# A change to a kernel

A Trainium2 kernel in raw Bass. Each change is traced through the code before it is run; then its result is given, and at the end why.

## The inputs

From the reference program:

~~~python
D_MODEL = 1024
BATCH = 1
SEQ = 256
DEPTH = 1
DEC_BATCH = 8
DEC_SEQ = 8
PAST_LEN = 2048
PAGE_SIZE = 128
MIX_WIDTH = D_MODEL
A_WIDTH = MIX_WIDTH // 2
A_HEADS = 4
A_HEAD_DIM = A_WIDTH // A_HEADS
CHUNK = 128
B_WIDTH = MIX_WIDTH - A_WIDTH
SSD_HEAD_DIM = 64
SSD_HEADS = B_WIDTH // SSD_HEAD_DIM
SSD_GROUPS = 2
HEADS_PER_GROUP = SSD_HEADS // SSD_GROUPS
SSD_STATE = 128
CONV_K = 4
CONV_DIM = B_WIDTH + 2 * SSD_GROUPS * SSD_STATE
IN_DIM = 2 * A_WIDTH + B_WIDTH + CONV_DIM + SSD_HEADS
N_EXPERTS = 32
TOP_K = 4
D_FF = D_MODEL
SWIGLU_LIMIT = 7.0
SWIGLU_ALPHA = 1.702
EXPERT_BLOCK = 128
EPS = 1e-6
kernel_name = 'hymba_gmlp_ssd_moe_adaln_step'
~~~

The reference program's inputs, by name, type and shape:

~~~text
x_prompt: float32 [1, 256, 1024]
x_sample: float32 [8, 8, 1024]
c_prompt: float32 [1, 1024]
c_sample: float32 [8, 1024]
state_ssm: float32 [1, 8, 8, 64, 128]
state_conv: float32 [1, 8, 3, 1024]
w_ada: float32 [1, 1024, 6144]
b_ada: float32 [1, 6144]
g_mix: float32 [1, 1024]
w_in: float32 [1, 1024, 2568]
g_v_a: float32 [1, 512]
w_spatial: float32 [1, 4, 128, 128]
b_spatial: float32 [1, 4, 128]
g_out_a: float32 [1, 512]
conv_w: float32 [1, 4, 1024]
conv_b: float32 [1, 1024]
dt_bias: float32 [1, 8]
a_log: float32 [1, 8]
d_skip: float32 [1, 8]
g_out_b: float32 [1, 512]
w_out: float32 [1, 1024, 1024]
g_ffn: float32 [1, 1024]
w_router: float32 [1, 1024, 32]
b_router: float32 [1, 32]
w_gate: float32 [1, 32, 1024, 1024]
b_gate: float32 [1, 32, 1024]
w_up: float32 [1, 32, 1024, 1024]
b_up: float32 [1, 32, 1024]
w_down: float32 [1, 32, 1024, 1024]
b_down: float32 [1, 32, 1024]
g_final: float32 [1024]
~~~

## The kernel

This version passes the check below. Parts that the changes do not touch are left out, as marked.

~~~python
from contextlib import ExitStack
import numpy as np
import concourse.bass as bass
from concourse import mybir
ALU = mybir.AluOpType
ACT = mybir.ActivationFunctionType
AX = mybir.AxisListType
F32 = mybir.dt.float32
I32 = mybir.dt.int32
U32 = mybir.dt.uint32
P = 128
D = 1024
KC = D // P
# ... lines 14 to 16 left out
TS = NSEQ * SL
T = TP + TS
# ... lines 19 to 45 left out
LOAD = CHUNKS * D
# ... lines 47 to 50 left out
PAIRS = NE // 2
# ... lines 52 to 86 left out
    out, at = {}, 0
# ... lines 88 to 91 left out
VEC, VECW = layout([("c", KC * (1 + NSEQ)), ("b_ada", 48), ("g_mix", KC), ("g_ffn", KC), ("g_final", KC),
# ... lines 93 to 97 left out
CON, CONW = layout([("ones", P), ("ident", P), ("upto", P), ("after", P), ("before", P),
                    ("upto_s", TS), ("after_s", TS), ("seq", NSEQ), ("rep", TS), ("iota", WIDE), ("thr", PASSES), ("eidx", P),
                    ("inv", NE), ("inv2", 2 * NE), ("tie", NE), ("tie_col", 1), ("gather32", NE)])
CONF = CON["upto"][0]
def constants():
# ... lines 103 to 105 left out
    def put(name, a):
        at = CON[name][0]
        out[:a.shape[0], at:at + a.shape[1]] = a
    ks, ms = k[:TS], m[:, :TS]
    same = ks // SL == ms // SL
    put("upto", (k <= m).astype(np.float32))
    put("after", (k > m).astype(np.float32))
    put("ident", (k == m).astype(np.float32))
    put("ones", np.ones((P, P), np.float32))
# ... lines 115 to 123 left out
    for half in range(2):
        at = CON["inv2"][0]
# ... lines 126 to 144 left out
VB = (2, 4, 5)
ZB = (2, 4, 5)
UB = (5, 2, 3)
LB = (6, 0)
GB = 1
YB = (3, 3, 6)
SPATIAL = (1, 7, 6)
CATB_B = (0, 1, 6)
CATB_A = (7, 3, 0)
STATEB = (5, 2, 0, 1)
HALF_SEQ = NSEQ // 2
# ... lines 156 to 162 stand in the diff
    def __call__(self, ins):
        self.count = self.count + 1
        self.n += 1
        ins.then_inc(self.sem, 1)
        self.eng.wait_ge(self.sem, self.count)
def wait(eng, sem, count):
    if not (isinstance(count, int) and count <= 0):
        eng.wait_ge(sem, count)
def turns(engine_loop, body):
    even = max(UNEVEN) // UNROLL + 1
    for i in range(even):
# ... lines 174 to 177 left out
def further_pairs(engine, there, begin, body, again):
    with engine.If(there(engine, 0) == 1):
        begin()
        body(0)
        with engine.If(there(engine, 1) == 1):
            with engine.Fori(1, MORE_PAIRS) as i:
                with engine.If(there(engine, i) == 1):
                    body(i)
        again()
def build(nc, d, out):
    with ExitStack() as ctx:
        arena = ctx.enter_context(nc.sbuf_tensor("arena", [P, ARENA], F32))
        used = [0]
        def view(at, shape, rows=P):
            n = int(np.prod(shape))
            ap = arena[0:rows, at:at + n]
# ... lines 194 to 207 left out
        row, row_at = sb([ROWW])
        assert row_at == extra_at + LOAD - AW and ROW["g_v"] == (0, AW)
        extra = view(extra_at, [LOAD])
        con, _ = sb([CONW])
        xT, _ = sb([KC, T])
# ... lines 213 to 220 left out
        cat, cat_at = sb([NT, D])
        htok = cat[:, 0:2]
        htok_s = view(cat_at + 2 * D, [AW])
# ... lines 224 to 231 left out
        rstd = tiny([T])
        rtok = tiny([NT])
        eps = tiny([1])
# ... lines 235 to 255 left out
        at = moe_at
# ... lines 257 to 259 left out
        for name, shape in [("X", [D]), ("g", [D]), ("s", [D]), ("y", [D]), ("selT", [T]), ("selw", [NT, 2 * CAP]),
# ... lines 261 to 317 left out
        y_sq = view(ring_at + spare[0] * LOAD, [KC, T])
        y_fin = view(ring_at + spare[1] * LOAD, [KC, T])
        ps = ctx.enter_context(nc.psum_tensor("ps", [P, 8, 512], F32))
        block_sems = {}
        def sem(name):
            if name not in block_sems:
                block_sems[name] = ctx.enter_context(nc.semaphore(name))
            return block_sems[name]
        def vc(name, shape=None, rows=P):
            a, w = VEC[name]
            ap = vec[0:rows, a:a + w]
            return ap if shape is None else ap.rearrange("p (a b) -> p a b", a=shape)
        def cn(name, rows=P, width=None):
            a, w = CON[name]
            return con[0:rows, a:a + (width or w)]
        def rw(name, rows=P):
            a, w = ROW[name]
            return row[0:rows, a:a + w]
        def wide(ap, axis, n):
            shape = list(ap.shape)
            ap = ap.unsqueeze(axis)
            shape.insert(axis, n)
            return ap.to_broadcast(shape)
        conv_w = vc("conv_w", TAPS)
        conv_b = vc("conv_b")
        b_in, b_down = vc("b_in"), vc("b_down")
        bada = vc("b_ada", 6)
        w_router = vc("w_router", KC)
        w_dt = vec[:, VEC["w_dt"][0]:VEC["w_dt"][0] + (KC - 1) * H + 32]
        w_sp = vc("w_sp", AH)
        prev = vc("prev", KC * NSEQ)
# ... lines 349 to 352 left out
        def line_seq(m, first, n):
            return line[:, m, SEQ0:CONVW].rearrange("p (b w) -> p b w", w=PAD + SL)[:, :, first:first + n]
# ... lines 355 to 360 left out
        x_sq, meansq, var_ready, root_ready, xn_ready = (sem(n) for n in ("x_sq", "meansq", "var_ready", "root_ready", "xn_ready"))
# ... lines 362 to 389 left out
            sem(n) for n in ("soft_in", "soft_out", "place_mm", "oh_ready", "more_mm", "more_ready",
                             "place_read", "more_read", "flag_ready"))
        tables_read = sem("tables_read")
        sel_ready, selw_ready, pick_ready, x_mm, x_ready = (
            sem(n) for n in ("sel_ready", "selw_ready", "pick_ready", "x_mm", "x_ready"))
        g_ready, sig_ready, act_ready, a_tr, actT_ready, y_ready, selT_tr, selT_ready, comb_mm, comb_added = (
            sem(n) for n in ("g_ready", "sig_ready", "act_ready", "a_tr", "actT_ready", "y_ready", "selT_tr", "selT_ready",
                             "comb_mm", "comb_added"))
        half_mm, act_half, a_tr_half, actT_half, down_half, half_copied = (
            sem(n) for n in ("half_mm", "act_half", "a_tr_half", "actT_half", "down_half", "half_copied"))
        x2_ready, xs2_ready, f_sq, root_done, yfin = (
# ... lines 401 to 407 stand in the diff
        w_front = d["w_front"]
        w_exp = d["w_exp"]
        def split_landed(k):
            return front_landed[k - SPLIT]
        def split_count(q, k):
            return 16 * (len(range(k - SPLIT, NF, FS)) + q - (PAIRS - UNROLL) + 1)
        def pair_slots(i, j):
            at = i if isinstance(i, int) else STEADY
            return [exp_slot((at * UNROLL + j) * PER + k) for k in range(PER)]
        def pair_loads(i, j):
            if isinstance(i, int):
# ... lines 419 to 423 left out
        def chunk(slot, kk):
            return room(slot)[:, kk * D:(kk + 1) * D]
        def exp_source(k, e):
            return w_exp[bass.ds(e(k % 2), 1), k // 2].rearrange("e p n -> p (e n)")
        def there(eng, i):
# ... lines 429 to 433 left out
        yT = out["yT"].rearrange("(c p) t -> p c t", p=P)
        block = ctx.enter_context(nc.Block())
        @block.sync
        def _(sp):
            sp.dma_start(xT, d["xT"].rearrange("(c p) t -> p c t", p=P)).then_inc(ld_x, 16)
            sp.dma_start(vec[:, 0:VECF], d["vec"][:, 0:VECF]).then_inc(ld_first, 16)
            sp.dma_start(con[:, 0:CONF], d["con"][:, 0:CONF]).then_inc(ld_first, 16)
# ... lines 441 to 448 left out
            def load_split(k, e, slots):
                w = [exp_source(k + s, e) for s in range(2)]
                for part in range(2):
                    c = slice(part * LOAD // 2, (part + 1) * LOAD // 2)
# ... lines 453 to 455 left out
            for u in range(NF):
# ... lines 457 to 459 left out
                if u == FIRST["xbc"] + 1:
                    sp.dma_start(con[:, CONF:], d["con"][:, CONF:]).then_inc(ld_con, 16)
# ... lines 462 to 544 left out
                es = [sp.value_load(expert_i[0:1, bass.ds(at, 1)], min_val=0, max_val=NE - 1) for at in listed(sp, i)]
                for k in range(PER):
                    if isinstance(i, int) and i == 0 and k < RING:
                        sp.wait_ge(exp_used, PAIRS * PER)
                    else:
                        behind = RING if k >= RING or isinstance(i, int) else (PER - RING if k < PER - RING else PER)
                        sp.wait_ge(exp_used, i * PER + (PAIRS * PER + k - behind + 1))
                    load_unit(k, lambda s: es[s], SLOT[k % RING])
            def store_y(first, last, count):
                sp.wait_ge(yfin, count)
                sp.dma_start(yT[:, first:last], y_fin[:, first:last]).then_inc(st_y, 16)
            def stored():
# ... lines 557 to 566 stand in the diff
            sp.wait_ge(st_conv, 16)
        @block.tensor
        def _(pe):
            def mm(o, l, r, start=True, stop=True):
                return pe.matmul(o, l, r, start=start, stop=stop, skip_group_check=True)
            def landed(u):
                pe.wait_ge(front_landed[u % FS], 16 * (u // FS + 1))
            def unit(u, c=2):
                return front[:, u % FS, :].rearrange("p (c n) -> p c n", c=c)
            def keep_warm(bank, n):
                for _ in range(n):
                    mm(ps[:, bank, 0:256], cn("ones"), con[:, 0:256])
            def mean_square(bank):
                for k in range(KC):
                    last = mm(ps[:, bank, 0:T], cn("ones"), sq[:, k, :], k == 0, k == KC - 1)
                last.then_inc(meansq, 1)
# ... lines 583 to 595 left out
            def ada_turn(n, s, bank):
                pe.wait_ge(adat_ready, n + 1)
                for c in range(0, AW, P):
                    last = pe.transpose(ps[:, bank, c:c + P], adat[:, n % 2, c:c + P], cn("ident"))
# ... lines 600 to 649 left out
            mm(ps[0:TS, 2, 64:64 + AH], cn("rep", SL), vc("b_sp")[0:SL, :]).then_inc(rep_mm, 1)
            def project(name, t, bank):
                t0, n = TILES[t]
                for k in range(KC):
# ... lines 654 to 659 left out
                    else:
                        for q in range(2):
                            c = slice(q * 256, (q + 1) * 256)
# ... lines 663 to 698 left out
            def turn_cat(t, bank, first, done):
                n = TILES[t][1]
                for m in range(4):
                    last = pe.transpose(ps[:, bank, m * P:m * P + n], cat[0:n, t, (first + m) * P:(first + m + 1) * P],
                                        cn("ident", n, n))
                last.then_inc(done, 1)
            def add_states(b):
                if b >= 2:
                    pe.wait_ge(sn_copied, 2 * (b - 1))
                for g in range(G):
                    for half in range(2):
                        rows = slice(half * TS // 2, (half + 1) * TS // 2)
                        last = mm(ps[:, STATEB[2 * (b % 2) + half], g * 256:(g + 1) * 256],
                                  bmask[rows, g, half * HALF_SEQ + b, :], xw_sample[rows, g * 256:(g + 1) * 256])
                last.then_inc(sn_mm, 1)
            pe.wait_ge(xbc_ready, KC)
            for t, (t0, n) in enumerate(TILES):
# ... lines 716 to 719 left out
                for m in range(4):
                    pe.transpose(ps[0:n, x_bank, m * P:(m + 1) * P], xbcT[:, m, t0:t0 + n], cn("ident"))
                for g in range(G):
                    last = pe.transpose(ps[0:n, b_bank, g * P:(g + 1) * P], xbcT[:, 4 + g, t0:t0 + n], cn("ident"))
# ... lines 724 to 731 left out
            mm(ps[:, 3, 6 * H:7 * H], cn("ones"), dta[:, 1, :])
            mm(ps[:, 3, 64:64 + NSEQ * H].rearrange("p (b h) -> p b h", b=NSEQ), cn("ones", TS), dseq[0:TS]).then_inc(decay_mm, 1)
# ... lines 734 to 799 left out
            def turn_token(t, k, src):
                n = TILES[t][1]
                if t < 2:
                    return pe.transpose(ps[:, HTOK[t] + k // 4, (k % 4) * P:(k % 4 + 1) * P], src, cn("ident"))
                dst = ps[k // 4 * n:k // 4 * n + n, HTOK[t], (k % 4) * P:(k % 4 + 1) * P]
                return pe.transpose(dst, src, cn("ident")) if k < 4 else mm(dst, src, cn("ident"))
            def shift_terms():
# ... lines 807 to 811 left out
                for k in range(KC):
                    turn_token(0, k, ada[:, SH_F, k, 0:1].to_broadcast([P, P]))
# ... lines 814 to 821 left out
            for m in range(KC):
# ... lines 823 to 843 left out
                if m == 6:
                    pe.wait_ge(logT_ready, 1)
                    logits_by_token(rstd)
# ... lines 847 to 866 left out
            for t, (t0, n) in enumerate(TILES):
                for c in range(0, P, n):
                    for j in (0, KC - 1):
                        last = mm(ps[c:c + n, 4, t:t + 1], sq[:, j, t0:t0 + n], cn("ones", P, 1), (t, j) == (0, 0), j > 0)
            last.then_inc(meansq, 1)
# ... lines 872 to 878 left out
            for t, (t0, n) in enumerate(TILES):
                for s in range(t + 1):
                    for c in range(0, P, n):
                        last = mm(ps[c:c + n, 4, t * NE:(t + 1) * NE], cn("before" if s == t else "ones", n if s == t else P, n),
                                  picked[0:TILES[s][1], s, :], s == 0, s == t)
            for t, (t0, n) in enumerate(TILES):
                last = mm(ps[:, 4, NT * NE:(NT + 1) * NE], cn("ones", n), picked[0:n, t, :], t == 0, t == NT - 1)
# ... lines 886 to 889 left out
            def gather(q):
# ... lines 891 to 898 left out
                for k in range(KC // 2):
                    for h in range(2):
                        rows = slice(h * TS, (h + 1) * TS)
                        last = mm(ps[:, 6 + h, k * P:(k + 1) * P], htok_s[rows, k * P:(k + 1) * P],
                                  moe["sel"][rows, 2, :], False, True)
                last.then_inc(x_mm, 1)
            def turn_act():
                for k in range(KC):
                    last = pe.transpose(ps[:, k // 4, (k % 4) * P:(k % 4 + 1) * P], A[:, k, :], cn("ident"))
                last.then_inc(a_tr, 1)
            def tiles_of(widths):
                wa = widths[0]
                tile_w = CAP if wa == CAP else NARROW
                return wa, [(slice(at, at + tile_w), 0 if at < wa else 1) for at in range(0, P, tile_w)]
# ... lines 913 to 916 left out
            def down_part(p, slots, widths, ks, quarter=None, bank=None):
                wa, tiles = tiles_of(widths)
                r = slice(0, 2) if quarter is None else slice(quarter, quarter + 1)
                w = [room(slots[2 * p + s]).rearrange("p (r k n) -> p r k n", r=2, k=KC) for s in range(2)]
                for k in ks:
                    for c, s in tiles:
                        if bank is None:
                            o = ps[c, 4 + p, :].rearrange("p (r n) -> p r n", r=2)[:, r]
                        else:
                            o = ps[c, bank, 0:D // 4].rearrange("p (r n) -> p r n", r=1)
# ... lines 927 to 952 left out
            def product(m, bank, rows, loads, slots, biases, widths=(CAP, CAP), between=None, half_done=None, q=None, lead=False):
# ... lines 954 to 957 left out
                for p in range(KC // CHUNKS):
# ... lines 959 to 966 left out
                    for at, (kk, half) in enumerate(order):
# ... lines 968 to 970 left out
                        for c, s in tiles:
                            last = mm(ps[c, bank + half, :], rows[:, CHUNKS * p + kk, c], w[s][kk][:, half * AW:(half + 1) * AW],
# ... lines 973 to 985 left out
            def turn_sel(q):
                pe.wait_ge(selw_ready, q + 1)
                for t, (t0, r) in enumerate(TILES):
                    last = pe.transpose(ps[:, 7, t0:t0 + r], moe["selw"][0:r, t, :], cn("ident", r, r))
                last.then_inc(selT_tr, 1)
            def pair(q, slots, loads, serial=False):
                first = isinstance(q, int) and q == 0
# ... lines 993 to 995 left out
                if first:
# ... lines 997 to 1002 left out
                if not first:
# ... lines 1004 to 1006 left out
                product(0, 0, X, loads[0:PER // 3], slots[0:PER // 3], (0, 1) if first else (0, 1, 2, 3), w,
                        (lambda: pe.wait_ge(x_ready, 1)) if first else None, lead=first)
                if first:
                    turn_table()
                product(1, 2, X, loads[PER // 3:2 * PER // 3], slots[PER // 3:2 * PER // 3], (2, 3) if first else (), w,
                        sort_table if first else None, q=q if split else None)
# ... lines 1013 to 1018 left out
                if not serial and not first:
# ... lines 1020 to 1026 left out
                down(loads[2 * PER // 3:PER], slots[2 * PER // 3:PER], w, later_middle, q if split else None, first)
            def last_down_bias():
                mm(ps[:, 4, :], moe["pick"][0:NE, :], b_down[0:NE, :], True, False)
                for quarter, bank in ((0, 5), (1, 6)):
                    c = slice(quarter * D // 4, (quarter + 1) * D // 4)
                    mm(ps[:, bank, 0:D // 4], moe["pick"][NE:2 * NE, :], b_down[NE:2 * NE, c], True, False)
            def last_pair(slots, loads):
# ... lines 1034 to 1042 left out
                def turn_half(h):
# ... lines 1044 to 1047 left out
                    for k in range(4 * h, 4 * h + 4):
                        last = pe.transpose(ps[:, h, (k % 4) * P:(k % 4 + 1) * P], A[:, k, :], cn("ident"))
# ... lines 1050 to 1060 left out
                down_part(0, slots, w, range(KC // 2, KC), 0)
                down_rest_landed(0, q)
                down_part(0, slots, w, range(KC), 1)
                down_landed(1, loads, slots)
                down_part(1, slots, w, range(KC), 0, 5).then_inc(down_half, 1)
                pe.wait_ge(selT_ready, q + 1)
                pe.wait_ge(half_copied, 2)
                combine_last((0, 1, 2, 3))
                down_rest_landed(1, q)
                down_part(1, slots, w, range(KC), 1, 6)
                pe.wait_ge(half_copied, 3)
                combine_last((4, 5))
# ... lines 1073 to 1083 stand in the diff
                pe.wait_ge(perm_ready, 1)
                mm(ps[:, 5, P:P + NE], cn("eidx", NE), perm[0:NE, :])
                mm(ps[0:NE, 5, 0:1], perm[0:NE, :], count[0:NE, :])
                pe.wait_ge(table_ready, 1)
                for t, (t0, n) in enumerate(TILES):
                    last = pe.transpose(ps[0:2 * NE, 4, t0:t0 + n], table[0:n, :, t], cn("ident", n, n))
                last.then_inc(tableT_mm, 1)
            def sort_table():
                pe.wait_ge(tableT_ready, 1)
                for t, (t0, n) in enumerate(TILES):
                    for c in range(0, P, n):
                        last = mm(ps[c:c + n, 4, 2 * NE * t:2 * NE * (t + 1)], tableT[0:2 * NE, t0:t0 + n], perm2[0:2 * NE, :])
# ... lines 1096 to 1098 left out
                for p in range(1, nf):
                    last = mm(ps[0:NE, 5, 8 + p:8 + nf], cn("ones", NE, NE), flag[0:NE, 0:nf - p], False, p == nf - 1)
                last.then_inc(place_mm, 1)
            def further_blocks():
                pe.wait_ge(oh_ready, 1)
                pe.wait_ge(comb_added, KC)
                for q, (l, r) in enumerate([(cn("eidx", NE), oh), (cn("ones", NE), ohb), (cn("ones", NE), oh)]):
# ... lines 1106 to 1110 left out
            def pe_turn(i):
                for j in range(UNROLL):
                    loads, slots = pair_loads(i, j), pair_slots(i, j)
                    if isinstance(i, int) and i * UNROLL + j == LAST:
                        last_pair(slots, loads)
                    else:
                        pair(i * UNROLL + j, slots, loads)
            turns(pe.Fori, pe_turn)
            final_sums(0)
            pe.wait_ge(more_ready, 1)
            def more_pair(i):
                loads = [i * (32 if k % RING < PER - RING else 16) +
# ... lines 1123 to 1129 stand in the diff
            step = Steps(act, act_steps)
            def root(k, ap):
                act.wait_ge(var_ready, k)
                A(ap, ap, ACT.Sqrt).then_inc(root_ready, 1)
            def modulate(k, shift):
                act.wait_ge(gain_ready, k)
                for m in range(KC):
                    act.wait_ge(xn_ready, 2 * (k - 1) + m // 4 + 1)
                    A(hT[:, m, 0:TP], hT[:, m, 0:TP], ACT.Identity, bias=ada[:, shift, m, 0:1],
                      scale=gain[:, m, 0:1]).then_inc(hp_ready, 1)
            act.wait_ge(ld_first, 32)
            act.wait_ge(c_zero, 1)
            A(csil[:, :, 0:9], vc("c", KC), ACT.Silu).then_inc(c_ready, 1)
            root(1, rstd)
            def copy_ada(n, bank):
# ... lines 1145 to 1147 left out
                A(adat[:, n % 2, :], ps[:, bank, :], ACT.Copy).then_inc(adat_ready, 1)
# ... lines 1149 to 1166 left out
            for i in range(KC):
                m = (i + 4) % KC
                act.wait_ge(xbc_mm, i + 1)
                A(line[:, m, PAD:SEQ0], ps[:, XBC[i], 0:TP], ACT.Copy)
                A(line_seq(m, PAD, SL), ps[:, XBC[i], TP:T].rearrange("p (b w) -> p b w", w=SL), ACT.Copy).then_inc(xbc_line, 1)
# ... lines 1172 to 1174 left out
                A(cacc[:, i % 2, :], line[:, m, 0:CONVN], ACT.Identity, bias=conv_b[:, m:m + 1],
                  scale=conv_w[:, 0, m:m + 1]).then_inc(conv_begun, 1)
# ... lines 1177 to 1179 left out
            A(dtT, ps[:, 3, 0:T], ACT.Copy).then_inc(dtT_ready, 1)
# ... lines 1181 to 1186 left out
            A(dte, dte, ACT.Exp, scale=-1.0).then_inc(dt_exp, 1)
            act.wait_ge(dt_one, 1)
            A(dtx, dtu, ACT.Ln).then_inc(dt_ln, 1)
            def square_x1(m):
                act.wait_ge(x1_ready, m + 1)
                A(xg[:, m, 0:TP], xT[:, m, 0:TP], ACT.Copy, scale=gain[:, m, 0:1]).then_inc(hp_ready, 1)
                A(sq[:, m, :], xT[:, m, :], ACT.Square).then_inc(x1_sq, 1)
            copy_ada(2, 7)
            for t, (t0, n) in enumerate(TILES):
                x_bank, b_bank = XB[t]
                act.wait_ge(xb_tr, t + 1)
                A(xs[0:n, t, :], ps[0:n, x_bank, :], ACT.Copy)
                A(btok[0:n, t, :], ps[0:n, b_bank, 0:G * P], ACT.Copy).then_inc(xb_tok, 1)
# ... lines 1200 to 1228 left out
            A(st0, ps[:, 7, :], ACT.Copy).then_inc(st0_ready, 1)
# ... lines 1230 to 1254 left out
            def copy_states(b):
                act.wait_ge(sn_mm, b + 1)
                for half in range(2):
                    if b:
                        act.wait_ge(sn_added, 2 * (b - 1) + half + 1)
                    A(snew[:, half, :], ps[:, STATEB[2 * (b % 2) + half], :], ACT.Copy).then_inc(sn_copied, 1)
            def copy_shift():
                act.wait_ge(logit_mm, 1)
                A(rstd[:, 0:TP], ps[:, 7, 0:1].to_broadcast([P, TP]), ACT.Copy)
                A(rstd[:, TP:T].rearrange("p (b j) -> p b j", b=NSEQ), wide(ps[:, 7, 1:1 + NSEQ], 2, SL), ACT.Copy).then_inc(logT_ready, 1)
                act.wait_ge(h_tr, 1)
                for t in range(2):
                    A(htok[:, t, :].rearrange("p (a b) -> p a b", a=2), ps[:, HTOK[0]:HTOK[0] + 2, :], ACT.Copy)
                A(htok_s, ps[:, HTOK[2], :], ACT.Copy).then_inc(htok_ready, 1)
# ... lines 1269 to 1275 left out
            A(logT, ps[:, 7, 0:T], ACT.Copy).then_inc(logT_ready, 1)
# ... lines 1277 to 1279 left out
            def from_banks(bank, name, done):
                A(moe[name].rearrange("p (a b) -> p a b", a=2), ps[:, bank:bank + 2, :], ACT.Copy).then_inc(done, 1)
# ... lines 1282 to 1284 left out
            def sigmoid(q):
                act.wait_ge(g_ready, q + 1)
                A(moe["s"], moe["g"], ACT.Sigmoid, scale=ALPHA).then_inc(sig_ready, 1)
# ... lines 1288 to 1290 left out
            def copy_sel(q):
                act.wait_ge(selT_tr, q + 1)
                A(moe["selT"], ps[:, 7, 0:T], ACT.Copy).then_inc(selT_ready, 1)
# ... lines 1294 to 1297 left out
            A(moe["X"][:, 0:AW], ps[:, 6, :], ACT.Copy).then_inc(half_copied, 1)
            A(moe["X"][:, AW:D], ps[:, 7, :], ACT.Copy).then_inc(x_ready, 1)
# ... lines 1300 to 1310 left out
            def last_copies():
                q = LAST
                for h in range(2):
                    if h == 0:
                        act.wait_ge(a_tr, q + 1)
                    else:
                        act.wait_ge(a_tr_half, 1)
                    A(moe["g"][:, h * AW:(h + 1) * AW], ps[:, h, :], ACT.Copy).then_inc(actT_half if h == 0 else actT_ready, 1)
                copy_sel(q)
                A(rstd[:, 0:1], eps, ACT.Sqrt)
                act.wait_ge(exp_used, q * PER + PER - 2)
                A(moe["y"][:, 0:AW], ps[:, 4, :], ACT.Copy).then_inc(half_copied, 1)
                act.wait_ge(down_half, 1)
# ... lines 1324 to 1329 stand in the diff
                for m in range(q, q + 2):
                    act.wait_ge(x2_ready, m + 1)
# ... lines 1332 to 1348 stand in the diff
                    copy(i + PAIRS)
            further_pairs(act, there, lambda: None, more_pair, lambda: squares(1))
        @block.vector
        def _(dve):
            V = nc.vector
            step = Steps(dve, dve_steps)
            def tt(o, a, b, op):
                return V.tensor_tensor(o, a, b, op)
            def inverse_root(k, o, src, n):
                V.tensor_scalar(o, src, 1.0 / n, EPS, ALU.mult, ALU.add).then_inc(var_ready, 1)
                dve.wait_ge(root_ready, k)
                step(V.reciprocal(o, o))
            def ada_rows(s, bank):
# ... lines 1362 to 1364 left out
                for h in range(2):
                    part = ada[:, s, 4 * h:4 * h + 4]
                    ins = tt(part, turned_sums[:, 0, h], wide(bada[:, s, 4 * h:4 * h + 4], 2, 9), ALU.add)
# ... lines 1368 to 1373 left out
            def gains(k, s, g):
                dve.wait_ge(ada_ready, {SC_M: 2, SC_F: 5}[s])
                V.scalar_tensor_tensor(gain, ada[:, s], 1.0, wide(vc(g), 2, 9), ALU.add, ALU.mult).then_inc(gain_ready, 1)
# ... lines 1377 to 1379 left out
            def modulate_sample(k, s):
                for q in (0, 4):
                    h = by_seq(hT[:, q:q + 4])
                    dve.wait_ge(xn_ready, 2 * (k - 1) + q // 4 + 1)
                    step(tt(h, h, wide(gain[:, q:q + 4, 1:9], 3, SL), ALU.mult))
                    tt(h, h, wide(ada[:, s, q:q + 4, 1:9], 3, SL), ALU.add).then_inc(hs_ready, 1)
            def normed(k, bank):
                dve.wait_ge(meansq, k)
                inverse_root({1: 1, 2: 5}[k], rstd, ps[:, bank, 0:T], D)
                for q in (0, 4):
                    tt(hT[:, q:q + 4], xT[:, q:q + 4], wide(rstd, 1, 4), ALU.mult).then_inc(xn_ready, 1)
            V.memset(eps, EPS)
            V.memset(csil, 0.0).then_inc(c_zero, 1)
            dve.wait_ge(ld_x, 16)
            tt(sq, xT, xT, ALU.mult).then_inc(x_sq, 1)
# ... lines 1395 to 1413 left out
            step(tt(dtx[:, 0:2, :], ps[:, 3, 320:320 + 2 * H].rearrange("p (t h) -> p t h", t=2), wide(rw("dt_bias"), 1, 2), ALU.add))
# ... lines 1415 to 1426 left out
            step(V.scalar_tensor_tensor(dta, dt, -1.0, wide(ea, 1, NT), ALU.mult, ALU.mult))
            tt(dseq[0:TS], wide(dta[0:TS, 2, :], 1, NSEQ), wide(cn("seq", TS), 2, H), ALU.mult).then_inc(dta_ready, 1)
            dve.wait_ge(dta_ready, 1)
            def decay_sel(i):
# ... lines 1431 to 1434 left out
                tt(sel_l[0:n, :, 0:n], wide(after(t), 1, H), wide(dta[0:n, t, :], 2, n), ALU.mult).then_inc(sl_ready, 1)
            def scores(i):
# ... lines 1437 to 1441 left out
                tt(gm[0:n, :, 0:n], ps[0:n, GB, 0:G * P].rearrange("p (g l) -> p g l", g=G)[:, :, 0:n], wide(upto(t), 1, G),
# ... lines 1443 to 1447 left out
                for g in range(G):
                    ins = tt(mdec[0:n, 4 * g:4 * g + 4, 0:n], Lx[0:n, 4 * g:4 * g + 4, 0:n], wide(gm[0:n, g, 0:n], 1, 4), ALU.mult)
# ... lines 1450 to 1452 left out
            def weight_x(t):
                n = TILES[t][1]
                tt(heads(xdt[0:n, t, :]), heads(xs[0:n, t, :]), wide(dt[0:n, t, :], 2, HD), ALU.mult).then_inc(xdt_ready, 1)
            def decay_x(t):
                n = TILES[t][1]
                tt(heads(xw_prompt[:, t, :] if t < 2 else xw_sample[0:TS]), heads(xdt[0:n, t, :]), wide(dec[0:n, 2 * t * H:(2 * t + 1) * H], 2, HD),
                   ALU.mult).then_inc(xw_ready, 1)
            def y_sum(i):
# ... lines 1461 to 1464 left out
                dst = cat[0:n, t, AW:D]
                if t:
                    step(tt(heads(xs[0:n, t, :]), heads(ps[0:n, 7 if t == 2 else 3, :]),
                            wide(dec[0:n, (2 * t + 1) * H:(2 * t + 2) * H], 2, HD), ALU.mult))
                    step(tt(dst, dst, xs[0:n, t, :], ALU.add))
                tt(dst, dst, ps[0:n, YB[i], :], ALU.add).then_inc(y_read, 1)
            def gate_b(t):
                n = TILES[t][1]
                dve.wait_ge(z_silu, t + 1)
                dst = cat[0:n, t, AW:D]
                tt(dst, dst, zs[0:n, t, :], ALU.mult).then_inc(gb_ready, 1)
            def add_bias(t):
                n = TILES[t][1]
                dve.wait_ge(s_mm, t + 1)
                tt(cat[0:n, t, 0:AW].rearrange("p (h e) -> p h e", h=AH), ps[0:n, SPATIAL[t], :].rearrange("p (h e) -> p h e", h=AH),
                   wide(bsp[0:n, t, :], 2, P), ALU.add).then_inc(s_read, 1)
# ... lines 1481 to 1485 left out
            def turned(t, bank, first, tr, count, done):
                t0, n = TILES[t]
                dve.wait_ge(tr, count)
                tt(catT[:, first:first + 4, t0:t0 + n], ps[:, bank, :].rearrange("p (m l) -> p m l", m=4)[:, :, 0:n],
                   wide(vc("g_cat")[:, first:first + 4], 2, n), ALU.mult).then_inc(done, 1)
            both = slice(0, 2)
# ... lines 1492 to 1498 left out
            def v_norm():
                dve.wait_ge(root_ready, 2)
                step(V.reciprocal(ssv, ssv))
                for rows, ts, n in ((P, both, 2), (TS, slice(2, 3), 1)):
                    v4 = vg[0:rows, ts].rearrange("p t (h e) -> p (t h) e", h=AH)
                    step(tt(v4, v4, wide(ssv[0:rows, ts].rearrange("p t h -> p (t h)"), 2, P), ALU.mult))
                    ins = tt(vg[0:rows, ts], vg[0:rows, ts], wide(rw("g_v", rows), 1, n), ALU.mult)
# ... lines 1506 to 1510 left out
            step(tt(w_sp, w_sp, wide(cn("upto"), 1, AH), ALU.mult))
            for h in range(AH):
                tt(wblk[0:TS, h, :].rearrange("p (b j) -> p b j", b=NSEQ), wide(ps[0:TS, 2, h * SL:(h + 1) * SL], 1, NSEQ),
                   cn("upto_s", TS).rearrange("p (b j) -> p b j", b=NSEQ), ALU.mult)
            for t in range(2):
                V.tensor_copy(bsp[:, t, :], vc("b_sp"))
# ... lines 1517 to 1536 left out
            step(tt(heads(st1), heads(st0), wide(dec[:, 6 * H:7 * H], 2, HD), ALU.mult))
# ... lines 1538 to 1569 left out
            def residual(m, src, gate, done):
                step(V.scalar_tensor_tensor(xT[:, m, 0:TP], src[:, 0:TP], ada[:, gate, m, 0:1], xT[:, m, 0:TP], ALU.mult, ALU.add))
                step(tt(tmp64.rearrange("p (b j) -> p b j", b=NSEQ), src[:, TP:T].rearrange("p (b j) -> p b j", b=NSEQ),
                        wide(ada[:, gate, m, 1:9], 2, SL), ALU.mult))
                tt(xT[:, m, TP:T], xT[:, m, TP:T], tmp64, ALU.add).then_inc(done, 1)
# ... lines 1575 to 1590 left out
            V.tensor_copy(htok_s.rearrange("p (k b j) -> p k b j", k=KC, b=NSEQ), wide(ada[:, SH_F, :, 1:9], 3, SL))
            for m in range(KC):
# ... lines 1593 to 1595 left out
                tt(xg[:, m, TP:T].rearrange("p (b j) -> p b j", b=NSEQ), xT[:, m, TP:T].rearrange("p (b j) -> p b j", b=NSEQ),
                   wide(gain[:, m, 1:9], 2, SL), ALU.mult).then_inc(hs_ready, 1)
                if m >= 2:
                    add_squares(m - 1)
                if m == 6:
                    dve.wait_ge(router_mm, 1)
                    tt(logit, by_tile(ps[:, 7, 0:NT * NE]), wide(rw("b_router"), 1, NT), ALU.add).then_inc(tables_read, 1)
            dve.wait_ge(meansq, 2)
            V.tensor_scalar(rtok, ps[:, 4, 0:NT], 1.0 / D, EPS, ALU.mult, ALU.add).then_inc(var_ready, 1)
            dve.wait_ge(root_ready, 5)
            step(V.reciprocal(rtok, rtok))
# ... lines 1607 to 1619 left out
            tt(topw[:, :, 0:TOPK], top[:, :, 0:TOPK], top[:, :, 0:1].to_broadcast([P, NT, TOPK]), ALU.subtract).then_inc(soft_in, 1)
            for t in range(NT):
                ins = tt(onehot[:, t * TOPK:(t + 1) * TOPK, :], wide(cn("iota", P, NE), 1, TOPK),
                         wide(topf[:, t, 0:TOPK], 2, NE), ALU.is_equal)
# ... lines 1624 to 1651 left out
            def pick_bias(widths, source, places):
                for s, at, n in columns(widths):
                    ins = V.tensor_copy(moe["pick"][:, at:at + n], source[:, bass.ds(places(s), 1)].to_broadcast([P, n]))
# ... lines 1655 to 1674 left out
            def activate_last():
# ... lines 1676 to 1682 left out
                gated(tt(by_seq(acc), by_seq(acc), wide(ada[:, GT_F, :, 1:9], 3, SL), ALU.mult))
                gated(tt(by_seq(xT), by_seq(xT), by_seq(acc), ALU.add))
                dve.wait_ge(sig_ready, q + 1)
                step(tt(g, g, s, ALU.mult))
                for h in range(2):
# ... lines 1688 to 1692 left out
                    gated(V.tensor_scalar(sh, ps[:, 2 + h, :], LIMIT, -LIMIT, ALU.min, ALU.max))
                    V.scalar_tensor_tensor(gh, sh, 1.0, gh, ALU.add, ALU.mult).then_inc(act_half if h == 0 else act_ready, 1)
            def prompt_chunk(m, src):
                return V.scalar_tensor_tensor(xT[:, m, 0:TP], src, ada[:, GT_F, m, 0:1], xT[:, m, 0:TP], ALU.mult, ALU.add)
            def add_last():
                for q in range(0, KC, 2):
                    for m in range(q, q + 2):
                        dve.wait_ge(comb_mm, LAST * KC + m + 1)
                        prompt_chunk(m, ps[:, m, 0:TP]).then_inc(x2_ready, 1)
                    held = acc[:, q:q + 2, TP:T].rearrange("p c (b j) -> p c b j", b=NSEQ)
                    tt(held, ps[:, q:q + 2, TP:T].rearrange("p c (b j) -> p c b j", b=NSEQ),
# ... lines 1704 to 1722 stand in the diff
            norm_token(2)
            pick_bias(caps(0), cn("gather32"), lambda s: s)
            counts = ps[:, 4, NT * NE:(NT + 1) * NE]
            V.scalar_tensor_tensor(keys, counts, float(NE), cn("tie"), ALU.mult, ALU.add)
            step(tt(above, counts, cn("gather32"), ALU.mult))
            step(V.tensor_reduce(count, above, AX.X, ALU.add))
            step(V.scalar_tensor_tensor(key, count, float(NE), cn("tie_col"), ALU.mult, ALU.add))
            step(V.tensor_scalar(above, keys, key, None, ALU.is_gt))
            step(V.tensor_reduce(ordinal, above, AX.X, ALU.add))
            V.tensor_scalar(perm2, cn("inv2"), ordinal, None, ALU.is_equal)
            V.tensor_scalar(perm, cn("inv"), ordinal, None, ALU.is_equal).then_inc(perm_ready, 1)
            dve.wait_ge(soft_out, 1)
            step(V.tensor_reduce(den, topw[:, :, 0:TOPK], AX.X, ALU.add))
            step(V.reciprocal(den, den))
            step(tt(topw[:, :, 0:TOPK], topw[:, :, 0:TOPK], wide(den, 2, TOPK), ALU.mult))
            for t in range(NT):
                ins = tt(onew[:, t * TOPK:(t + 1) * TOPK, :], onehot[:, t * TOPK:(t + 1) * TOPK, :],
                         wide(topw[:, t, 0:TOPK], 2, NE), ALU.mult)
# ... lines 1741 to 1746 left out
            V.tensor_tensor(flag[0:NE, :], ps[0:NE, 5, 0:1].to_broadcast([NE, PASSES]), cn("thr", NE), ALU.is_gt).then_inc(flag_ready, 1)
# ... lines 1748 to 1756 left out
            def block_marks():
# ... lines 1758 to 1764 left out
                tt(ohb[0:NE], oh[0:NE], wide(cn("thr", NE), 2, LW), ALU.mult).then_inc(oh_ready, 1)
# ... lines 1766 to 1780 left out
            def dve_turn(i):
                nonlocal start
                for j in range(UNROLL):
                    q = i * UNROLL + j
                    first, last = isinstance(q, int) and q == 0, isinstance(q, int) and q == PAIRS - 1
                    step.count, step.n = start + j * OWN + i * (UNROLL * OWN), 0
                    if first:
# ... lines 1788 to 1797 left out
                    if first:
# ... lines 1799 to 1802 left out
                    if first:
                        block_marks()
                    if not first:
# ... lines 1806 to 1819 left out
            def more_pair(i):
                q = i + PAIRS
                step.count, step.n = begun + i * EACH, 0
                dve.wait_ge(comb_mm, q * KC)
                select_further(i)
                es = listed(dve, i)
                select_weighted((CAP, CAP), of_more, lambda s, t, r: wgt_s[0:r, bass.ds(es[s], 1), t:t + 1].rearrange("p e t -> p (e t)"))
                pick_bias((CAP, CAP), perm, lambda s: es[s])
                activate_gate(q)
                activate_up(q)
                for m in range(KC):
                    dve.wait_ge(comb_mm, q * KC + (m + 1))
                    residual(m, ps[:, (2, 3, 6)[m % 3], 0:T], GT_F, comb_added)
# ... lines 1833 to 1839 stand in the diff
        def _(pool):
            Q = nc.gpsimd
            step = Steps(pool, pool_steps)
            step(Q.memset(line[:, :, 0:PAD], 0.0))
            step(Q.memset(cmask, 0.0))
            pool.wait_ge(ld_vec, 16)
            for m in range(KC):
                ins = Q.tensor_copy(line_seq(m, 0, PAD), prev[:, m * NSEQ:(m + 1) * NSEQ, :])
            ins.then_inc(line_ready, 1)
            pool.wait_ge(xbc_line, KC)
            step(Q.tensor_copy(cnew[:, :, 0:PAD], line[:, :, TP:TP + PAD]))
            for m in range(KC):
                ins = Q.tensor_copy(cnew[:, m, PAD:].rearrange("p (b w) -> p b w", w=PAD), line_seq(m, SL, PAD))
            ins.then_inc(cnew_ready, 1)
            pool.wait_ge(xbc_ready, KC)
            for g in range(G):
                diag = cmask[:, g, :].rearrange("p (b w) -> p b w", w=TS + SL)[:, :, 0:SL]
                ins = Q.tensor_copy(diag, xbcT[:, 6 + g, TP:T].rearrange("p (b w) -> p b w", w=SL))
# ... lines 1858 to 1861 left out
            for t, (t0, n) in enumerate(TILES):
                Q.tensor_tensor(cat[0:n, t, AW:D].rearrange("p (h e) -> p h e", h=H),
                                xs[0:n, t, :].rearrange("p (h e) -> p h e", h=H),
                                wide(rw("d_skip", n), 2, HD), ALU.mult).then_inc(skip_ready, 1)
            for g in range(G):
                ins = Q.tensor_tensor(bmask[0:TS, g], wide(btok[0:TS, 2, g * P:(g + 1) * P], 1, NSEQ),
                                      wide(cn("seq", TS), 2, P), ALU.mult)
            ins.then_inc(bmask_ready, 1)
            pool.wait_ge(y_mm, 1)
            pool.wait_ge(decays, 1)
            pool.wait_ge(v_ready, 1)
            s0h = s0T.rearrange("p b (h e) -> p (b h) e", e=HD)
            for c in range(0, NSEQ * H, 2 * H):
                ins = Q.tensor_tensor(s0h[:, c:c + 2 * H], s0h[:, c:c + 2 * H], wide(dec[:, 64 + c:64 + c + 2 * H], 2, HD), ALU.mult)
            step(ins)
            for b in range(HALF_SEQ):
                for half in range(2):
# ... lines 1879 to 1891 stand in the diff
            pool.wait_ge(st_conv, 16)
def kernel(**inputs):
    import concourse.bacc as bacc
    from concourse.bass_utils import run_bass_kernel_spmd
    a = {k: np.asarray(v) for k, v in inputs.items()}
    def feat(x):
        x = x.reshape(-1, x.shape[-1] // P, P)
        return x
    def chunk_first(x):
        return feat(x).transpose(2, 1, 0).reshape(P, -1)
    def row_first(x):
        return feat(x).transpose(2, 0, 1).reshape(P, -1)
    x = np.concatenate([a["x_prompt"].reshape(-1, D), a["x_sample"].reshape(-1, D)])
    c = np.concatenate([a["c_prompt"], a["c_sample"]])
    b_sp = a["b_spatial"][0].T
    parts = {
        "c": chunk_first(c), "b_ada": row_first(a["b_ada"]), "g_mix": row_first(a["g_mix"]), "g_ffn": row_first(a["g_ffn"]),
        "g_final": row_first(a["g_final"][None]),
# ... lines 1910 to 1916 left out
        "prev": chunk_first(a["state_conv"][0].reshape(NSEQ * PAD, D)),
    }
    vec = np.concatenate([parts[n] for n in VEC], axis=1)
    row = np.concatenate([a[n].reshape(1, -1) for n in ("g_v_a", "dt_bias", "a_log", "d_skip", "b_router")], axis=1)
    def unit(w, c, columns):
        return feat(w.T).transpose(2, 1, 0)[:, c, columns].reshape(P, UNIT)
    def front_unit(m, j):
        two, four = slice(2 * j, 2 * j + 2), slice(4 * j, 4 * j + 4)
        if m.startswith("ada"):
            s = int(m[3:])
            return unit(a["w_ada"][0], two, slice(s * D, (s + 1) * D))
        if m == "xbc":
            return unit(a["w_in"][0], two, slice(3 * AW, 3 * AW + D))
        if m in ("u", "v", "z"):
            at = ("u", "v", "z").index(m) * AW
            return unit(a["w_in"][0], four, slice(at, at + AW))
        at = (2 * j + 4) % KC
        return unit(a["w_out"][0], slice(at, at + 2), slice(0, D))
    w_exp = np.stack([a[n][0] for n in ("w_gate", "w_up")], axis=1)
    w_exp = w_exp.reshape(NE, PER // 3, CHUNKS, P, D).transpose(0, 1, 3, 2, 4).reshape(NE, PER // 3, P, LOAD)
    w_down = a["w_down"][0].reshape(NE, KC, P, 2, 2, D // 4).transpose(0, 3, 2, 4, 1, 5).reshape(NE, 2, P, LOAD)
    w_exp = np.concatenate([w_exp, w_down], axis=1)
    arrays = {
        "xT": x.T, "vec": vec, "row": row, "con": constants(),
# ... lines 1941 to 1946 left out
    shapes = {"yT": (D, T), "convT": (D, PAD * (1 + NSEQ)), "v": (TS, AW), "ssmpT": (P, AW), "ssmsT": (P, NSEQ, AW)}
# ... lines 1948 to 1952 left out
    return (
        np.ascontiguousarray(y[:TP]).reshape(1, TP, D),
        np.ascontiguousarray(y[TP:]).reshape(NSEQ, SL, D),
        np.ascontiguousarray(r["out_ssmpT"].T).reshape(1, 1, H, HD, P),
        np.ascontiguousarray(conv[:PAD]).reshape(1, 1, PAD, D),
        np.ascontiguousarray(r["out_ssmsT"].transpose(1, 2, 0)).reshape(1, NSEQ, H, HD, P),
        np.ascontiguousarray(conv[PAD:]).reshape(1, NSEQ, PAD, D),
        np.ascontiguousarray(r["out_v"]).reshape(1, NSEQ, SL, AW),
    )
~~~

## The check

Each version is built for the chip and then run in the instruction-level simulator with its race detector on. The run must end, and the outputs must be finite and agree with the reference within bounds. A version can fail by a data race, a semaphore race, a deadlock, NaN or inf, wrong values, a read of memory that it has not written, or a refusal by the build. The simulator fills memory that was never written with NaN and refuses most reads of bytes that still belong to an earlier tile.

## Change 1, to the kernel above

~~~diff
--- before.py
+++ after.py
@@ -156,7 +156,7 @@
 OUTB = (6, 4)
 HTOK = (2, 0, 5)
 TURNED = (1, 0, 2)
-POOL_Y = 3
+TOKENS = T // 4
 class Steps:
     def __init__(self, eng, sem):
         self.eng, self.sem, self.count, self.n = eng, sem, 0, 0
@@ -401,7 +401,7 @@
             sem(n) for n in ("x2_ready", "xs2_ready", "f_sq", "root_done", "yfin"))
         fold_steps, more_added = sem("fold_steps"), sem("more_added")
         lead_landed = sem("lead_landed")
-        rstd_ready, yfin_pool, sq_sums = (sem(n) for n in ("rstd_ready", "yfin_pool", "sq_sums"))
+        rstd_ready, y_gained = (sem(n) for n in ("rstd_ready", "y_gained"))
         st_early, st_conv, st_ssms, st_y = (sem(n) for n in ("st_early", "st_conv", "st_ssms", "st_y"))
         cnew_ready = sem("cnew_ready")
         dve_steps, act_steps, pool_steps = sem("dve_steps"), sem("act_steps"), sem("pool_steps")
@@ -557,10 +557,10 @@
                 sp.wait_ge(st_y, 16 * (KC // 2))
             def store_again():
                 for q in range(0, KC, 2):
-                    store_y(q, q + 2, KC - POOL_Y + q + 2)
+                    store_y(q, q + 2, KC // 2 + q + 2)
                 sp.wait_ge(st_y, 2 * 16 * (KC // 2))
-            for first, last in ((POOL_Y, 5), (5, 7), (7, KC)):
-                store_y(first, last, last - POOL_Y)
+            for q in (0, 4):
+                store_y(q, q + 2, q // 2 + 1)
             sp.wait_ge(more_ready, 1)
             further_pairs(sp, there, stored, more_loads, store_again)
             stored()
@@ -1073,11 +1073,16 @@
                 pe.wait_ge(y_ready, q + 1)
                 combine_last((6, 7))
             def final_sums(r):
-                pe.wait_ge(sq_sums, r + 1)
-                mm(ps[:, 0, 0:T], cn("ones"), y_sq[:, 0, :], True, False)
-                for m in range(4, KC):
+                for m in range(KC):
                     pe.wait_ge(f_sq, 4 * r + m // 2 + 1)
-                    last = mm(ps[:, 0, 0:T], cn("ones"), y_sq[:, m, :], False, m == KC - 1)
+                    for g in range(4):
+                        last = mm(ps[32 * g:32 * g + 32, 0, 0:TOKENS], cn("ones", P, 32), y_sq[:, m, g * TOKENS:(g + 1) * TOKENS],
+                                  m == 0, m == KC - 1)
+                last.then_inc(meansq, 1)
+                pe.wait_ge(rstd_ready, r + 1)
+                for g in range(4):
+                    one = cn("ident")[:, 32 * g:32 * g + 1].to_broadcast([P, P])
+                    last = mm(ps[:, 1, g * TOKENS:(g + 1) * TOKENS], one, rstd[:, 0:TOKENS])
                 last.then_inc(meansq, 1)
             nf = PASSES
             def turn_table():
@@ -1123,7 +1128,7 @@
                          16 * (sum(exp_slot(n) == SLOT[k % RING] for n in range(PAIRS * PER)) + k // RING + 1) for k in range(PER)]
                 pair(i + PAIRS, [SLOT[k % RING] for k in range(PER)], loads, True)
                 combine(i + PAIRS)
-            further_pairs(pe, there, lambda: pe.wait_ge(yfin, KC - POOL_Y), more_pair, lambda: final_sums(1))
+            further_pairs(pe, there, lambda: pe.wait_ge(yfin, KC // 2), more_pair, lambda: final_sums(1))
         @block.scalar
         def _(act):
             A = nc.scalar.activation
@@ -1324,6 +1329,8 @@
                 A(moe["y"][:, AW:AW + 256], ps[:, 5, 0:256], ACT.Copy).then_inc(half_copied, 1)
                 squares_of(0)
                 squares_of(2)
+                gained(0)
+                gained(2)
                 act.wait_ge(exp_used, q * PER + PER)
                 A(moe["y"][:, AW + 256:D], ps[:, 6, 0:256], ACT.Copy).then_inc(y_ready, 1)
             def squares_of(q):
@@ -1332,17 +1339,24 @@
                     A(y_sq[:, m, 0:TP], xT[:, m, 0:TP], ACT.Square)
                 act.wait_ge(xs2_ready, q // 2 + 1)
                 A(y_sq[:, q:q + 2, TP:T], xT[:, q:q + 2, TP:T], ACT.Square).then_inc(f_sq, 1)
+            def gained(q):
+                for m in range(q, q + 2):
+                    last = A(y_fin[:, m, :], xT[:, m, :], ACT.Copy, scale=vc("g_final")[:, m:m + 1])
+                last.then_inc(y_gained, 1)
             turns(act.Fori, act_turn)
             def squares(r):
                 for q in range(0 if r else 4, KC, 2):
                     if r:
                         act.wait_ge(more_added, 1)
                     squares_of(q)
-                act.wait_ge(meansq, r + 3)
-                A(rstd, ps[:, 0, 0:T], ACT.Sqrt, bias=eps, scale=1.0 / D).then_inc(root_done, 1)
+                act.wait_ge(meansq, 3 + 2 * r)
+                A(rstd[:, 0:TOKENS], ps[:, 0, 0:TOKENS], ACT.Sqrt, bias=eps, scale=1.0 / D).then_inc(root_done, 1)
             squares(0)
-            act.wait_ge(yfin_pool, 1)
-            act.dma_start(yT[:, 0:POOL_Y], y_fin[:, 0:POOL_Y]).then_inc(st_y, 16)
+            gained(4)
+            gained(6)
+            for q in (2, 6):
+                act.wait_ge(yfin, q // 2 + 1)
+                act.dma_start(yT[:, q:q + 2], y_fin[:, q:q + 2]).then_inc(st_y, 16)
             act.wait_ge(more_ready, 1)
             def more_pair(i):
                 for copy in (copy_x, sigmoid, copy_act, copy_sel, copy_y):
@@ -1704,19 +1718,18 @@
                        wide(ada[:, GT_F, q:q + 2, 1:9], 3, SL), ALU.mult).then_inc(comb_added, 2)
                     dve.wait_ge(comb_added, LAST * KC + q + 2)
                     tt(xT[:, q:q + 2, TP:T], xT[:, q:q + 2, TP:T], acc[:, q:q + 2, TP:T], ALU.add).then_inc(xs2_ready, 1)
-                    if q == 2:
-                        sum_squares(0)
-            def sum_squares(r):
-                dve.wait_ge(f_sq, 4 * r + 2)
-                gated(tt(y_sq[:, 0:2], y_sq[:, 0:2], y_sq[:, 2:4], ALU.add))
-                tt(y_sq[:, 0], y_sq[:, 0], y_sq[:, 1], ALU.add).then_inc(sq_sums, 1)
             def final_norm(r):
                 dve.wait_ge(root_done, r + 1)
-                V.reciprocal(rstd, rstd).then_inc(rstd_ready, 1)
-                dve.wait_ge(rstd_ready, r + 1)
-                for m in range(0 if r else POOL_Y, KC):
-                    V.scalar_tensor_tensor(y_fin[:, m, :], xT[:, m, :], vc("g_final")[:, m:m + 1], rstd, ALU.mult,
-                                           ALU.mult).then_inc(yfin, 1)
+                V.reciprocal(rstd[:, 0:TOKENS], rstd[:, 0:TOKENS]).then_inc(rstd_ready, 1)
+                dve.wait_ge(meansq, 3 + 1 + 2 * r)
+                if r == 0:
+                    for q in range(0, KC, 2):
+                        dve.wait_ge(y_gained, q // 2 + 1)
+                        tt(y_fin[:, q:q + 2], y_fin[:, q:q + 2], wide(ps[:, 1, 0:T], 1, 2), ALU.mult).then_inc(yfin, 1)
+                else:
+                    for m in range(KC):
+                        V.scalar_tensor_tensor(y_fin[:, m, :], xT[:, m, :], vc("g_final")[:, m:m + 1], ps[:, 1, 0:T], ALU.mult,
+                                               ALU.mult).then_inc(yfin, 1)
             gated = Steps(dve, fold_steps)
             OWN = 2
             select(caps(0), of(rank, 0))
@@ -1833,7 +1846,6 @@
                 assert step.n == EACH
             def norm_again():
                 V.memset(mark, 0.0).then_inc(more_added, 1)
-                sum_squares(1)
                 final_norm(1)
             further_pairs(dve, there, lambda: None, more_pair, norm_again)
         @block.gpsimd
@@ -1879,13 +1891,6 @@
                     pool.wait_ge(sn_copied, 2 * b + half + 1)
                     at = half * HALF_SEQ + b
                     Q.tensor_tensor(s0T[:, at, :], s0T[:, at, :], snew[:, half, :], ALU.add).then_inc(sn_added, 1)
-            pool.wait_ge(x2_ready, POOL_Y)
-            pool.wait_ge(xs2_ready, 2)
-            for m in range(POOL_Y):
-                ins = Q.tensor_scalar(y_fin[:, m, :], xT[:, m, :], vc("g_final")[:, m:m + 1], None, ALU.mult)
-            step(ins)
-            pool.wait_ge(rstd_ready, 1)
-            Q.tensor_tensor(y_fin[:, 0:POOL_Y], y_fin[:, 0:POOL_Y], wide(rstd, 1, POOL_Y), ALU.mult).then_inc(yfin_pool, 1)
             pool.wait_ge(st_ssms, 16 * NSEQ // 2)
             pool.wait_ge(st_early, 32)
             pool.wait_ge(st_early, 32)
~~~

### Trace

**Step 1: hunks in order.**
- Header: `POOL_Y` goes and `TOKENS = T // 4` comes. T = 256 + 64 = 320, so TOKENS = 80.
- Semaphores: `yfin_pool` and `sq_sums` go, `y_gained` comes.
- SP: first stores become q = 0 and 4, and `store_again` counts are rebased.
- PE `final_sums`: squares go into four quadrants of bank 0. A second set of matmuls spreads `rstd` into bank 1, with two `meansq` increments per round.
- PE further pairs: begin wait becomes `yfin >= 4`.
- ACT: `gained(q)` writes `y_fin`. The root covers 80 columns. ACT stores q = 2 and 6.
- DVE: `sum_squares` goes, and `final_norm` reads bank 1.
- Pool: its share of `y_fin` goes.

**Step 2: is the quadrant sum sound?** For each m, g = 0..3 writes `ps[32g:32g+32, 0, 0:80]` with `cn("ones", P, 32)` and tokens 80g..80g+79. The stationary is [128,32], the moving operand [128,80], the output [32,80]. Start partitions 0, 32, 64 and 96 are legal column tiles.

Four groups are open in one bank, each with start at m = 0. Could g = 1's start erase g = 0's partial? The Trainium skill's PSUM page limits the clearing to the bank times the written 32-partition quadrants, and says that groups in different quadrants are independent. The printed rank code does the same at t = 2 (c = 0 and c = 64 both start at s = 0, then accumulate at s = 1). The partials survive. All 32 rows of quadrant g hold the sum for its tokens.

**Step 3: is every square written before it is read?** g = 3 covers columns 240..319, across the prompt/sample boundary at 256. `squares_of(q)` writes 0:256 per m, then 256:320 for both, and only the last increments `f_sq`. ScalarE is strict FIFO. PE waits `4r + m//2 + 1`: m = 0 needs 1, m = 4 needs 3, m = 7 needs 4. ACT supplies 1 and 2 in `last_copies`, 3 and 4 in `squares(0)`. With `sum_squares` gone, nothing modifies `y_sq[:,0:4]` behind PE's back.

**Step 4: banks 0 and 1 against their last readers.** In `add_last`, DVE reads `ps[:, 0]`, `ps[:, 1]` and then `ps[:, 0:2, TP:T]`. `xs2_ready` reaches 1 only after the wait on `comb_added`, hence after that last read. `squares_of(0)` waits for it before `f_sq` = 1. So PE writes bank 0 after those reads, and bank 1 later still. ACT's copies of banks 0 and 1 stand earlier in its own stream. No conflict is left.

**Step 5: the spread.** ACT waits `meansq >= 3`, reads `ps[:, 0, 0:80]` on 128 partitions, all written, and writes `rstd[:, 0:80]`. DVE takes the reciprocal after `root_done` and increments `rstd_ready`; PE waits for that. The stationary `cn("ident")[:, 32*g:32*g+1].to_broadcast([P, P])` is ones in row 32g and zeros elsewhere, so the output is `rstd[32g, n]` on every partition, placed at tokens 80g..80g+79. Four starts in bank 1 clear bits, not data, and no group there accumulates. The columns 0:320 are all written within one 2 KiB bank. Zero times another row is finite, since all rows hold reciprocals of positive roots.

**Step 6: `meansq` counts.** DVE's earlier waits use 1 and 2. Round 0 adds 3 and 4, round 1 adds 5 and 6. ACT waits 3 + 2r = 3, 5; DVE waits 4 + 2r = 4, 6. Value 4 cannot come before ACT's root, because PE stands at `rstd_ready`. In round 1, ACT rewrites `rstd` only after 5, which lies behind PE's round-0 reads of it.

**Step 7: could the new PE wait close a cycle?** PE at `rstd_ready` needs DVE, which needs `root_done`, which needs ACT at `meansq` 3, which PE has already signalled. ACT reaches it after `squares_of(4)` and `squares_of(6)`, fed by `add_last`. `gained(0)` and `gained(2)` stand before `y_ready` on ACT, but they wait on nothing themselves. The unprinted lines before `final_norm(0)` do not show, yet PE work past `final_sums(0)` is further pairs only, gated by `yfin`.

**Step 8: early writes into `y_fin`.** The ring slot `spare[1]` is defined in lines left out. Is it free when `gained(0)` and `gained(2)` write columns 0:1280? The removed Pool code wrote 0:960 after `x2_ready >= 3` and `xs2_ready >= 2`. ACT now writes after `x2_ready >= 4` and `xs2_ready >= 2`, no weaker. The added stretch 960:1280 lies in the first 2048 columns, which, if `spare[1]` is a down slot (the print does not show it), would be the quarter-0 half of a down slot. PE has only quarter-1 reads left by then (`down_part(1, ..., 1, 6)`). `gained(4)` and `gained(6)` follow `meansq >= 3`, after all of PE's weight reads.

**Step 9: operands of `gained` and of the product.** `xT` for q..q+1 is final after `squares_of(q)`'s waits. Copy with a [P,1] scale is already used for `xg`. `g_final` is part of `vec`, whose other fields ACT reads much earlier (`conv_w`). `y_gained` counts 1..4 match DVE's `q // 2 + 1`. The DVE product has shapes [P,2,320], one input in SBUF and `wide(ps[:, 1, 0:T], 1, 2)` as its one PSUM input, which is legal.

**Step 10: stores.** Round 0 gives `yfin` 1..4. SP waits 1 and 3 for q = 0 and 4; ACT waits 2 and 4 for q = 2 and 6. Four DMAs make `st_y` = 64, which `stored` expects. PE's begin wait is 4. Round 1 adds eight increments; `store_again` waits 6, 8, 10, 12, with chunks q and q+1 done at 4 + q + 2. The total is 128, as waited. SP's further loads into the ring come after `st_y` 64, so after every read of `y_fin` and `y_sq`.

**Step 11: removed waits.** DVE loses its `f_sq` wait; its next writes are `xT[:, 4:8]`, not the chunks ACT is reading. The self-wait on `rstd_ready` is replaced by `meansq` 4, which lies behind it. `gated` keeps its own count, so two fewer uses do not shift any target. Pool loses its waits along with its only accesses there. In round 1, DVE writes `y_fin` after `meansq` 6, behind PE's use of the slots.

**Step 12: forecast.** No fault has been found. The riskiest new access is ACT's early write of `y_fin` in a ring slot, closed by `act.wait_ge(xs2_ready, q // 2 + 1)` at q = 2. The four concurrent groups in bank 0 come next, closed by the per-quadrant clearing. The version should pass.

Verdict before the run: it passes the check (chance of passing: 90 in 100).

### Result

The version passed the check. It also gave the right result on a Trainium2 chip.

## Why change 1 passed

A near version failed with a data race:

~~~text
PsumBankConflict: PSUM bank conflict (core 0): PE WRITE(ps) and the earlier PE WRITE(ps) both use PSUM bank 1, partitions 0-31, and nothing orders them: the earlier instruction is PE instruction #3457 and engine PE is only synchronized with PE instructions through #3456. PSUM collision: two Tensor Engine matmuls from different row tiles (stationary operands at SBUF partitions 0 and 32, tiling mode 32x128) write the same PSUM bank quadrant (partitions 0-127 and 0-127) without ordering. The PE array runs different row tiles of one tiling mode concurrently; on trn2 this is NRT error 1004 (PSUM_COLLISION) at 4 or more fp32 columns per matmul and silently wrong sums at 1-2 columns.
[cut]
~~~

From that version to this one:

~~~diff
--- before.py
+++ after.py
@@ -1082,7 +1082,6 @@
                 pe.wait_ge(rstd_ready, r + 1)
                 for g in range(4):
-                    rows = slice(32 * g, 32 * g + 32)
-                    one = con[rows, CON["ident"][0] + 32 * g:CON["ident"][0] + 32 * g + 1].to_broadcast([32, P])
-                    last = mm(ps[:, 1, g * TOKENS:(g + 1) * TOKENS], one, rstd[rows, 0:TOKENS])
+                    one = cn("ident")[:, 32 * g:32 * g + 1].to_broadcast([P, P])
+                    last = mm(ps[:, 1, g * TOKENS:(g + 1) * TOKENS], one, rstd[:, 0:TOKENS])
                 last.then_inc(meansq, 1)
             nf = PASSES
~~~

The easiest place to break was the second half of `final_sums`, where four matmuls write different columns of PSUM bank 1 with no wait between them. Each output spans all 128 partitions.

The passing code takes `cn("ident")[:, 32 * g:32 * g + 1].to_broadcast([P, P])` against `rstd[:, 0:TOKENS]`. Both operands start at partition 0 and use all 128 rows, so no two row tiles can overlap. The single one in row 32g picks that row, and the other rows of `rstd` hold finite values.

The near version sliced both operands with `rows`, making 32-row tiles starting at 0, 32, 64 and 96. The message names stationary operands at partitions 0 and 32, tiling mode 32x128, writing bank 1. The differing lines are the only ones that set this.

The message and the Trainium skill's PSUM page give the same rule: different row tiles of one tiling mode must not write one bank and quadrant unordered, which here holds even at disjoint columns. The sums in bank 0 are the allowed case: full-height operands, with column tiles in separate quadrants. The passing version gave the right result on the chip; the near version on the chip was not run.

The trace in hindsight. The forecast was right. Step 5 decided it by tracing a full-height selector and a finite product, but neither it nor the list in step 12 raised the row-tile collision, the fault one slice away. Step 8 rested on left-out lines: `spare[1]` is not printed, so "the quarter-0 half of a down slot" was a guess. Step 7 also leaned on unprinted lines before `final_norm(0)`. The pass settles both doubts for these inputs, as well as the four open groups in bank 0.

To carry over. When a change issues several small matmuls into one PSUM bank, compare the start partitions and row counts of their SBUF operands: different row tiles of one tiling mode writing the same quadrant need ordering even at disjoint columns, while full-height operands avoid it.
